# Hybrid layer: differential attention, gated recurrence and gated feed-forward, two sequences

A Trainium2 kernel in Tile, and a series of changes to it. Each change is traced through the code, then its result is given.

The kernel runs a 512-token prompt and a 1024-token sample through an RMS-normalised input projection, four differential-attention heads, four chunks of a two-direction gated recurrence, an output projection and a gated feed-forward layer. Most large matmul operands are split into a high and a low part and multiplied in two or three TensorE passes into PSUM; for the sample, the gate and up products of the feed-forward layer combine blocks by seven-product recurrences fed by `weight_parts` and `token_parts`. Vector and Scalar evacuate PSUM and, with GpSimd, prepare tiles, and intermediate results go through DRAM tiles such as `qkv`, `cat`, `xdram` and `hid`. Python generators interleaved by `advance` fix the order in which code is emitted; named rings and PSUM tags hand out slots, and the framework derives every semaphore from the recorded reads and writes. Row normalisation goes through `inv_rms_cols`, `rsqrt_cols` and `bcast_cols`, which spread per-token columns over all 128 partitions with a matmul by `onesq`.

## The inputs

The reference program's inputs, by name, type and shape:

~~~text
x_prompt: float32 [1, 512, 1024]
x_sample: float32 [1, 1024, 1024]
norm_mix: float32 [1, 1024]
w_in: float32 [1, 1024, 2560]
conv_w: float32 [1, 4, 512]
conv_b: float32 [1, 512]
w_rg: float32 [1, 2, 8, 64, 64]
b_rg: float32 [1, 2, 512]
w_ig: float32 [1, 2, 8, 64, 64]
b_ig: float32 [1, 2, 512]
lru_lambda: float32 [1, 2, 512]
lambda_q1: float32 [1, 64]
lambda_k1: float32 [1, 64]
lambda_q2: float32 [1, 64]
lambda_k2: float32 [1, 64]
subln_g: float32 [1, 128]
w_out: float32 [1, 1024, 1024]
norm_ffn: float32 [1, 1024]
w_gate: float32 [1, 1024, 2816]
w_up: float32 [1, 1024, 2816]
w_down: float32 [1, 2816, 1024]
norm_final: float32 [1024]
~~~

## The kernel

This version passes the check below. Parts that the changes do not touch are left out, as marked.

~~~python
from contextlib import ExitStack
from itertools import cycle
import numpy as np
import concourse.bass as bass
import concourse.bacc as bacc
import concourse.tile as tile
from concourse import mybir
from concourse.bass_utils import run_bass_kernel_spmd
F32 = mybir.dt.float32
F32R = mybir.dt.float32r
I32 = mybir.dt.int32
F16 = mybir.dt.float16
AF = mybir.ActivationFunctionType
ALU = mybir.AluOpType
PSUM = bass.MemoryType.PSUM
DRAM = bass.MemoryType.DRAM
P = 128
D = 1024
KC = D // P
SEQ_P = 512
SEQ_S = 1024
BLK = 512
NH = 4
DK = 64
NF = 2816 // P
NP = NF // 2
EPS = 1e-6
LAM_INIT = 0.2
HALF = (P, BLK)
GELU_C = 0.7978845608028654
GELU_A = 0.044715
TABW = 1920
SLOPES = [2.0 ** (-8.0 * (h + 1) / NH) for h in range(NH)]
C_MIX, C_FFN, C_FIN, C_CW, C_CB, C_BR, C_BI, C_LAM, C_SUB = 0, 8, 16, 24, 40, 44, 52, 60, 68
NPAR = 69
# ... lines 36 to 39 left out
YV, YF, YL, YT = 1.0, 1.5, 3.0, 1.5
GRP, LB, FINE = 1, 5, 4
ORDER = 0, 4, 1, 5, 6, 7, 2, 3
SKEW = (0, 1)
WARM = 16
YG = 0.6
POOL_X = (3,6)
POOL_P = (1, 3, 5)
POOL_S = ()
POOL_E = (0,)
POOL_Q = ()
FORMS_T = (0, 0, 0, 0)
FORMS_S = (0, 1, 1, 1, 0, 1, 1)
HP_RINGS = ("raw",) * 3 + ("pg",) * 3
def advance(main, total, *sides):
    done = 0.0
    debt = [0.0] * len(sides)
    for cost in main:
        done += cost
        for i, (gen, share, lo, hi) in enumerate(sides):
            while debt[i] < share * min(max((done / total - lo) / (hi - lo), 0.0), 1.0):
                try:
                    debt[i] += next(gen)
                except StopIteration:
                    debt[i] = float("inf")
def take(gen, n):
    for _ in range(n):
        yield next(gen)
def drain(gen):
    for _ in gen:
        pass
def build(tc, io, es):
    nc = tc.nc
    V, A, T, G = nc.vector, nc.scalar, nc.tensor, nc.gpsimd
    VG = (nc.vector, nc.gpsimd)
    def pool(stack, name, bufs=1, **kw):
        return stack.enter_context(tc.tile_pool(name=name, bufs=bufs, **kw))
    cp = pool(es, "const")
    pool(es, "edge_left").tile([P, 32], F32, name="edge_left")
    smp = pool(es, "small", 2)
    dram = pool(es, "dram", 1, space=DRAM)
    rings = {}
    es.enter_context(tc.tile_pool(name="edge", bufs=1, side="right")).tile([P, 56], F32, name="edge")
    def ring(stack, name, bufs, side="left"):
        p = pool(stack, name, bufs, side=side)
        rings[name] = lambda shape, n, dt=F32: p.tile(list(shape), dt, name=n, tag=name)
    def small(n, name, bufs=2):
        return smp.tile([P, n], F32, name=name, tag=name, bufs=bufs)
    banks = {}
    def psum(stack, **bufs):
        for name, n in bufs.items():
            banks[name] = pool(stack, "ps_" + name, n, space=PSUM)
    def bank(name, tag):
        return banks[tag].tile([P, BLK], F32, name=name, tag=tag)
    def bank2(name, shape):
        return banks["sc"].tile(shape, F32, name=name, tag="sc")
    ring(es, "raw", N_RAW)
    ring(es, "main", 17)
    ring(es, "w", 6)
    tabs = [dram.tile([P, TABW], F16, name=f"tab{h}") for h in range(NH)]
    par = cp.tile([P, NPAR], F32, name="par")
    nc.scalar.dma_start(par, io["par"])
    ident = cp.tile([P, P], F32, name="ident")
    nc.scalar.dma_start(ident, io["ident"])
    onesq = cp.tile([P, P], F32, name="onesq")
    V.memset(onesq, 1.0)
    ones = onesq[:, 0:1]
    eps = cp.tile([P, 1], F32, name="eps")
    V.memset(eps, EPS)
    mhalf = cp.tile([P, 8], F32, name="mhalf")
    V.memset(mhalf, -0.5)
    warm = cp.tile([P, 1], F32, name="warm")
    A.activation(warm, ones, AF.Exp)
    neglam = cp.tile([P, 1], F32, name="neglam")
    subg = cp.tile([P, 1], F32, name="subg")
    hb = cp.tile([P, 16], F32, name="hb")
    n4sp = cp.tile([P, 8], F32, name="n4sp")
    p4sp = cp.tile([P, 8], F32, name="p4sp")
    def split(h, l, src, eng=V):
        A.copy(h, src)
        eng.tensor_tensor(l, src, h.bitcast(F32), ALU.subtract)
    def constants():
        for i in range(2):
            w = TABW // 2
            d32 = rings["att"]([P, w], "d32")
            nc.sync.dma_start(d32, io["dist"][:, i * w:(i + 1) * w])
            for hd in range(NH):
                d16 = rings["att"]([P, w], "d16", F16)
                A.mul(d16, d32, -8.0 * SLOPES[hd])
                nc.sync.dma_start(tabs[hd][:, i * w:(i + 1) * w], d16)
        lv = rings["att"]([P, 4, DK], "lv")
        nc.sync.dma_start(lv, io["lvec"])
        pr = rings["att"]([P, 2, DK], "pr")
        V.tensor_tensor(pr, lv[:, 0:4:2], lv[:, 1:4:2], ALU.mult)
        tmp = rings["att"]([P, 8, 8], "tmp")
        sm = tmp[:, 0, 0:2]
        V.tensor_reduce(sm, pr, mybir.AxisListType.X, ALU.add)
        ex = tmp[:, 1, 0:2]
        A.activation(ex, sm, AF.Exp)
        V.scalar_tensor_tensor(neglam, ex[:, 1:2], -LAM_INIT, ex[:, 0:1], ALU.add, ALU.subtract)
        V.tensor_scalar(subg, par[:, C_SUB:C_SUB + 1], 1.0 - LAM_INIT, None, ALU.mult)
        V.tensor_scalar(hb, par[:, C_BR:C_BR + 16], 0.5, None, ALU.mult)
        lam = par[:, C_LAM:C_LAM + 8]
        mx = tmp[:, 2]
        ab = tmp[:, 3]
        V.tensor_scalar(mx, lam, -1.0, 0.0, ALU.mult, ALU.max)
        V.scalar_tensor_tensor(ab, mx, 2.0, lam, ALU.mult, ALU.add)
        u = tmp[:, 4]
        A.activation(u, ab, AF.Exp, scale=-1.0)
        s = tmp[:, 5]
        V.tensor_scalar(s, u, 2.0, None, ALU.add)
        V.reciprocal(s, s)
        V.tensor_tensor(s, s, u, ALU.mult)
        s2 = tmp[:, 6]
        V.tensor_tensor(s2, s, s, ALU.mult)
        acc = tmp[:, 7]
        V.tensor_scalar(acc, s2, 1.0 / 15, 1.0 / 13, ALU.mult, ALU.add)
        for k in (11, 9, 7, 5, 3, 1):
            V.tensor_tensor(acc, acc, s2, ALU.mult)
            V.tensor_scalar(acc, acc, 1.0 / k, None, ALU.add)
        V.tensor_tensor(acc, acc, s, ALU.mult)
        V.scalar_tensor_tensor(acc, acc, 2.0, mx, ALU.mult, ALU.add)
        V.tensor_scalar(n4sp, acc, -4.0, None, ALU.mult)
        V.tensor_scalar(p4sp, acc, 4.0, None, ALU.mult)
    plan, ahead = [], []
    def fetch(n):
        while plan and len(ahead) < n:
            key = plan.pop(0)
            r = rings["raw"]([P, KC, P], "wr")
            nc.sync.dma_start(r, io[key[0]][key[1]].rearrange("p (k m) -> p k m", k=KC))
            h = rings["w"]([P, KC, P], "wh", F32R)
            l = rings["w"]([P, KC, P], "wl", F32R)
            A.copy(h, r)
            V.tensor_tensor(l, r, h.bitcast(F32), ALU.subtract)
            ahead.append((key, (h, l)))
    def load_w(name, i):
        fetch(AHEAD + 1)
        key, w = ahead.pop(0)
        assert key == (name, i), (key, name, i)
        return w
    def mm3(out, wh, wl, ah, al, first, last, more=False):
        T.matmul(out, lhsT=wh, rhs=ah, start=first, stop=False, skip_group_check=more)
        T.matmul(out, lhsT=wh, rhs=al, start=False, stop=False, skip_group_check=more)
        T.matmul(out, lhsT=wl, rhs=ah, start=False, stop=last, skip_group_check=more)
    class Block:
        def __init__(self, name, dt=F32, ring="main"):
            self.t = [rings[ring]([P, 2, BLK], f"{name}{i}", dt) for i in range(4)]
        def __getitem__(self, c):
            return self.t[c // 2][:, c % 2]
    class Ring:
        def __init__(self, gen, n):
            self.gen, self.n, self.q = gen, n, []
        def fill(self):
            while len(self.q) <= self.n:
                self.q.append(next(self.gen, None))
        def __next__(self):
            self.fill()
            return self.q.pop(0)
    def dense(out, w, act, order=tuple(range(KC))):
        for i, k in enumerate(order):
            mm3(out, w[0][:, k], w[1][:, k], act[0][k], act[1][k], i == 0, i == KC - 1)
    def rsqrt_cols(ve, n, who="m"):
        r = small(n, f"rs{who}{n}")
        t = small(n, f"rt{who}{n}")
        G.tensor_tensor(r, ve, mhalf[:, 0:n], ALU.pow)
        G.tensor_tensor(t, r, r, ALU.mult)
        G.tensor_tensor(t, t, ve, ALU.mult)
        G.tensor_scalar(t, t, -0.5, 1.5, ALU.mult, ALU.add)
        G.tensor_tensor(r, t, r, ALU.mult)
        return r
    def bcast_cols(tag, r, c0, who="m", n=4):
        bc = bank("bc", tag)
        for i in range(n):
            dg = small(P, "dg")
            A.activation(dg, ident, AF.Copy, scale=r[:, c0 + i:c0 + i + 1])
            T.matmul(bc[:, i * P:(i + 1) * P], lhsT=onesq, rhs=dg, start=True, stop=True)
        return bc[:, 0:n * P]
    def rms_rows(tag, x):
        acc = rings["mh"](HALF, "sqa")
        A.activation(acc, x[0], AF.Square)
        for c in range(1, KC):
            sq = rings["mh"](HALF, "sq")
            A.activation(sq, x[c], AF.Square)
            V.tensor_tensor(acc, acc, sq, ALU.add)
        return inv_rms(tag, acc)
    def inv_rms_cols(tag, acc, n=4):
        ss = bank("ss", tag)
        for i in range(n):
            T.matmul(ss[:, i:i + 1], lhsT=acc[:, i * P:(i + 1) * P], rhs=ones, start=True, stop=True)
        ve = small(n, f"ve{n}")
        A.activation(ve, ss[:, 0:n], AF.Identity, scale=1.0 / D, bias=eps)
        return rsqrt_cols(ve, n)
    def inv_rms(tag, acc, n=4):
        return bcast_cols(tag, inv_rms_cols(tag, acc, n), 0, n=n)
    def chunks(dram, c, n=2):
        return dram[:, c * BLK:(c + n) * BLK].rearrange("p (c t) -> p c t", c=n)
    length = {"p": SEQ_P, "s": SEQ_S}
    qkv = {s: [dram.tile([P, n], F32, name=f"qkv{s}{i}") for i in range(12)] for s, n in length.items()}
    cat = {s: [dram.tile([P, n], F32, name=f"cat{s}{i}") for i in range(8)] for s, n in length.items()}
    acts, rows = {}, {}
    def load_block(b, other=None, xring="raw"):
        h, l = acts[b] = Block(f"xh{b}", F32R), Block(f"xl{b}", F32R)
        acc = rings["mh"](HALF, "sqa")
        pages = []
        def square(c):
            r = pages[c // 2][:, c % 2]
            sq = rings["mh"](HALF, "sq") if c else acc
            A.activation(sq, r, AF.Square)
            if c:
                V.tensor_tensor(acc, acc, sq, ALU.add)
        def load():
            i = len(pages)
            pages.append(rings[xring]([P, 2, BLK], "xc"))
            nc.sync.dma_start(pages[i], chunks(io["xt"][b], 2 * i))
        for c in range(KC):
            if c == 0 and other is not None:
                for i in range(4):
                    load()
                    if i == 0:
                        other()
            elif c % 2 == 0 and other is None:
                load()
            r = pages[c // 2][:, c % 2]
            g = par[:, C_MIX + c:C_MIX + c + 1]
            A.activation(h[c], r, AF.Copy, scale=g)
            V.scalar_tensor_tensor(l[c], r, g, h[c].bitcast(F32), ALU.mult, ALU.subtract)
            if b:
                square(c)
            yield 2.0
        if b == 0:
            for c in range(KC):
                square(c)
        r = inv_rms_cols("lru", acc)
        if b:
            yield YL
        bc = bcast_cols("lru", r, 0)
        rows[b] = rings["rows"](HALF, f"rms{b}")
        A.copy(rows[b], bc)
        yield 2.0
    def qkv_tiles(*heads):
        return [t for h in heads for t in (h, 4 + h, 8 + h)]
    def lru_tiles(*chunks):
        return [t for c in chunks for t in (12 + c, 16 + c)]
    IN_P = qkv_tiles(0, 1, 2, 3) + lru_tiles(0, 1, 2, 3)
    IN_S = sum((lru_tiles(i - 4) if i > 3 else qkv_tiles(i) for i in ORDER), [])
    def proj(s, blocks, tiles, ready):
        first = len(blocks) + GRP
        n = len(blocks) * BLK
        xr = None
        for t0 in [0] + list(range(first, len(tiles))):
            group = tiles[t0:t0 + (1 if t0 else first)]
            w, dst = {}, {}
            for m in group:
# ... lines 293 to 295 left out
                elif m >= 12:
# ... lines 297 to 299 left out
                    dst[m] = xr[:, 2:n + 2]
            def scaled(pm, m, b):
                o = slice(b * BLK, (b + 1) * BLK)
                if m in dst:
                    V.tensor_tensor(dst[m][:, o], pm, rows[blocks[b]], ALU.mult)
                else:
                    ev = rings["mh"](HALF, "ev")
                    V.tensor_tensor(ev, pm, rows[blocks[b]], ALU.mult)
                    nc.scalar.dma_start(qkv[s][m][:, o], ev)
# ... lines 309 to 323 left out
    def lru(s, ready):
# ... lines 325 to 327 left out
        for _ in range(4):
# ... lines 329 to 331 left out
            gr = rings["lh"]((P, 4, P), "gr")
            nc.sync.dma_start(gr, io["w_gates"][c].rearrange("p (k m) -> p k m", k=4))
            gh = rings["lh"]((P, 4, P), "gh", F32R)
            gl = rings["lh"]((P, 4, P), "gl", F32R)
            split(gh, gl, gr)
            xc = rings["lru"]([P, n], "xcv")
            def col(o):
                return par[:, o:o + 1]
            A.activation(xc, xr[:, 0:n], AF.Identity, scale=col(C_CW + 4 * c), bias=col(C_CB + c))
            for j in range(1, 4):
                V.scalar_tensor_tensor(xc, xr[:, j:j + n], col(C_CW + 4 * c + j), xc, ALU.mult, ALU.add)
# ... lines 343 to 348 left out
            for dirs in ((0, 1),) if n == BLK else ((0,), (1,)):
                m = len(dirs)
                def tiles(name):
                    t = rings["lru"]([P, m, n], name)
                    return t, [t[:, i] for i in range(m)]
                t2, tr = tiles("tr")
                b2, bv = tiles("ti")
                for i, d in enumerate(dirs):
                    k = 4 * d + c
                    for b in range(nb):
                        w = slice(b * BLK, (b + 1) * BLK)
                        for t, g, o in ((tr, 0, 0), (bv, 1, 8)):
                            pr = bank("pr", "lru")
                            mm3(pr, gh[:, 2 * d + g], gl[:, 2 * d + g], xh[:, w], xl[:, w], True, True)
                            A.activation(t[i][:, w], pr, AF.Tanh, scale=0.5, bias=hb[:, k + o:k + o + 1])
                            yield YG
                a2, av = tiles("a")
                for i, d in enumerate(dirs):
                    k = 4 * d + c
                    A.activation(av[i], tr[i], AF.Exp, scale=n4sp[:, k:k + 1], bias=n4sp[:, k:k + 1])
                    A.activation(tr[i], tr[i], AF.Tanh, scale=p4sp[:, k:k + 1], bias=p4sp[:, k:k + 1])
                    V.scalar_tensor_tensor(bv[i], bv[i], 1.0, xc, ALU.add, ALU.mult)
                    for b in range(nb):
                        w = slice(b * BLK, (b + 1) * BLK)
                        sq = rings["lh"](HALF, "sqg")
                        A.activation(sq, av[i][:, w], AF.Square)
                        V.scalar_tensor_tensor(tr[i][:, w], sq, 1.0, tr[i][:, w], ALU.add, ALU.mult)
                    yield 2.0 * z
                A.activation(t2, t2, AF.Sqrt, scale=0.25)
                yield 1.0 * z
                V.scalar_tensor_tensor(b2, t2, 5e-7, b2, ALU.max, ALU.mult)
                for i, d in enumerate(dirs):
                    o = slice(None, None, -1) if d else slice(None)
                    V.tensor_tensor_scan(bv[i][:, o], av[i][:, o], bv[i][:, o], 0.0, ALU.mult, ALU.add)
                hs += bv
                yield 1.9 * z * m
            V.tensor_tensor(hs[0], hs[0], hs[1], ALU.add)
            ge = rings["lru"]([P, n], "ge")
            A.activation(ge, gt, AF.Square)
            V.scalar_tensor_tensor(ge, ge, 1.0 / GELU_A, gt, ALU.add, ALU.mult)
            A.activation(ge, ge, AF.Tanh, scale=GELU_C * GELU_A)
            V.scalar_tensor_tensor(ge, ge, 1.0, gt, ALU.add, ALU.mult)
            yield 3.0 * z
            V.scalar_tensor_tensor(ge, hs[0], 0.5, ge, ALU.mult, ALU.mult)
            nc.scalar.dma_start(cat[s][4 + c], ge)
            yield 2.7 * z
    def two(n, name, dt=F32, ring="att"):
        if n == BLK:
            t = rings[ring]([P, 2, n], name, dt)
            return [t[:, 0], t[:, 1]]
        return [rings[ring]([P, n], f"{name}{m}", dt) for m in range(2)]
    def attention(s, done, vo):
        n = length[s]
        nk = n // P
        z = n / SEQ_S
        for hd in range(NH):
            while 8 + hd not in done[s]:
                yield 1.3
            tab = rings["att"]([P, TABW], "tab", F16)
            nc.sync.dma_start(tab, tabs[hd])
            def both(i, n=n, w=slice(None)):
                r = two(n, "ld", ring="main")
                for m in range(2):
                    src = qkv[s][i][m * DK:(m + 1) * DK, w]
                    nc.sync.dma_start(r[m][0:DK], src)
                    nc.sync.dma_start(r[m][DK:P], src)
                return r
            r = both(4 + hd)
            K = two(n, "kt", F32R)
            for m in range(2):
                A.copy(K[m], r[m])
                V.tensor_tensor(K[m][DK:P], r[m][DK:P], K[m][DK:P].bitcast(F32), ALU.subtract)
                yield 1.2 * z
            vr = rings[vo]([P, n], "vr")
            nc.sync.dma_start(vr, qkv[s][8 + hd])
            vh, vl = two(n, "v", F32R)
            for g in range(n // BLK):
# ... lines 426 to 453 left out
            def values(g, wh, wl):
# ... lines 455 to 464 left out
                def squares():
                    for j in range(2):
                        T.matmul(pv[:, 256 + j:257 + j], lhsT=sq[:, j * P:(j + 1) * P], rhs=ones, start=True, stop=True)
                    vg = ve[:, 2 * g:2 * g + 2]
                    zg = z0[:, 2 * g:2 * g + 2]
                    V.scalar_tensor_tensor(vg, zg, EPS, zg, ALU.mult, ALU.mult)
                    V.scalar_tensor_tensor(vg, pv[:, 256:258], 1.0 / P, vg, ALU.mult, ALU.add)
                late.append(squares)
            wt, late, prev = [], [], None
            for j in range(nk):
                if j % 4 == 0:
                    r = both(hd, BLK, slice(j * P, j * P + BLK))
                    qh, ql = two(BLK, "qh", F32R), two(BLK, "ql", F32R)
                    for m in range(2):
# ... lines 479 to 485 left out
                for m in range(2):
                    sc = sc2[:, m] if n == BLK else bank2("sc", [P, n])
                    for b in range(n // BLK):
                        w = slice(b * BLK, (b + 1) * BLK)
                        T.matmul(sc[:, w], lhsT=qh[m][:, qs], rhs=K[m][:, w], start=True, stop=False)
                        T.matmul(sc[:, w], lhsT=ql[m][:, qs], rhs=K[m][:, w], start=False, stop=True)
                    mn = small(1, "mn", 4)
                    V.tensor_tensor_reduce(out=pp[m], in0=sc, in1=tab[:, 896 - q0:896 - q0 + n], scale=-0.125,
                                           scalar=3e38, op0=ALU.add, op1=ALU.min, accum_out=mn)
                    zz = z0[:, j:j + 1] if m == 0 else small(1, "z1", 4)
                    A.activation(pp[m], pp[m], AF.Exp, scale=-1.0, bias=mn, accum_out=zz)
                    zs.append(zz)
                    if late:
                        late.pop()()
                    yield 1.5 * z
                    if prev and m == SKEW[0]:
                        yield next(prev)
                    if prev and m == SKEW[1]:
                        yield from prev
                        prev = None
                prev = weights(j, pp, zs)
            yield from prev
            yield YV
            late.pop()()
            r = rsqrt_cols(ve, nk, "a")
            yield YV * z
            for g in range(n // BLK):
                w = slice(g * BLK, (g + 1) * BLK)
                bc = bcast_cols("pv", r, 4 * g, "a")
                V.scalar_tensor_tensor(ot[:, w], ot[:, w], subg, bc, ALU.mult, ALU.mult)
                nc.scalar.dma_start(cat[s][hd][:, w], ot[:, w])
                yield 1.5
    LAST = (4, 5, 6, 7, 0, 1, 2, 3)
    def out_load(s, b, iring):
        act = Block("ih", F32R, iring), Block("il", F32R, iring)
        for c in LAST:
            r = rings["mh"](HALF, "ir")
            nc.sync.dma_start(r, cat[s][c][:, b * BLK:(b + 1) * BLK])
            split(act[0][c], act[1][c], r)
        return act
    def out_proj(acts, blocks, tags):
        sums = {}
        i = 0
        for m in range(KC):
            w = load_w("w_out", m)
            for act, g in zip(acts, blocks):
                pm = bank("po", tags[i % len(tags)])
                i += 1
                dense(pm, w, act, LAST)
                x = rings["xh"](HALF, "xh")
                nc.sync.dma_start(x, io["xt"][g][:, m * BLK:(m + 1) * BLK])
                V.tensor_tensor(x, x, pm, ALU.add)
                nc.scalar.dma_start(xdram[g][:, m * BLK:(m + 1) * BLK], x)
                sq = rings["sums"](HALF, f"sq{g}")
                A.activation(sq, x, AF.Square)
                if m:
                    V.tensor_tensor(sums[g], sums[g], sq, ALU.add)
                else:
                    sums[g] = sq
                yield 5.1
        for g in blocks:
            yield sums[g]
    xdram = [dram.tile([P, KC * BLK], F32, name=f"xd{b}") for b in range(3)]
    def norm_ffn(y, x, c, bc):
        V.scalar_tensor_tensor(y, x, par[:, C_FFN + c:C_FFN + c + 1], bc, ALU.mult, ALU.mult)
    hid = [dram.tile(list(HALF), F32, name=f"hid{f}") for f in range(NF)]
    hid_s = [[dram.tile(list(HALF), F32, name=f"hs{q}_{j}") for j in range(NP)] for q in range(7)]
    class Part:
        def __init__(self, name, ring, w):
            self.name, self.ring, self.w, self.h, self.l = name, ring, w, [], []
        def put(self, src, eng=None):
            n = 2 * BLK // self.w
            h, l = (rings[self.ring]([P, n, self.w], self.name + i, F32R) for i in "hl")
            A.copy(h, src)
            (eng or V).tensor_tensor(l, src, h.bitcast(F32), ALU.subtract)
            self.h += [h[:, q] for q in range(n)]
            self.l += [l[:, q] for q in range(n)]
    def parts_of(rs, w):
        return [Part(f"b{i}{w}", r, w) for i, r in enumerate(rs)]
    def minus(out, a, b, eng=nc.gpsimd):
        eng.tensor_tensor(out, a, b, ALU.subtract)
    def weight_parts(pooled, early=()):
        for j in range(NP):
            for name in ("w_gate", "w_up"):
                r = []
                for f in (j, j + NP):
                    r.append(rings["raw"]([P, KC, P], "wr"))
                    nc.sync.dma_start(r[-1], io[name][f].rearrange("p (k m) -> p k m", k=KC))
                a11, a12, a21, a22 = (x[:, k:k + 4] for x in r for k in (0, 4))
                s1, s2, s3 = (rings[q]((P, 4, P), f"s{i}") for i, q in enumerate(early or ("mh",) * 3))
                early = ()
                for i, src in enumerate((a11, s2, a12, s3, s1, a22, s2)):
                    if i == 1:
                        nc.gpsimd.tensor_tensor(s1, a21, a22, ALU.add)
                        minus(s2, s1, a11)
                    elif i == 3:
                        minus(s3, a11, a21)
                    elif i == 6:
                        minus(s2, a12, s2)
                    h = rings["w"]((P, 2, 4, P), "ws", F32R)
                    A.copy(h[:, 0], src)
                    (nc.gpsimd if i in pooled else V).tensor_tensor(h[:, 1], src, h[:, 0].bitcast(F32), ALU.subtract)
                    yield h[:, 0], h[:, 1]
    def product(out, w, act, first):
        for k in range(4):
            mm3(out, w[0][:, k], w[1][:, k], act.h[k], act.l[k], first and k == 0, k == 3, not first)
            if k % FINE == FINE - 1 and k < 3:
                yield 3 * FINE * act.w / 2400
    def pair_products(res, ws, acts, tag, uring, keep):
        B11, B12, B21, B22, T1, T2, T3, T4 = acts
        n = B11.w
        cost = (3 * ((4 - 1) % FINE + 1)) * n / 2400
        if keep:
            x, y, z = (bank(i, t) for i, t in zip("xyz", tag))
        else:
            xz, y = bank("xz", tag), bank("y", tag)[:, 0:n]
            x, z = xz[:, 0:n], xz[:, n:2 * n]
        u = rings[uring]([P, 2, n], "u")
        u2, u3 = u[:, 0], u[:, 1]
        e = rings["mh"]([P, 1 if keep else 2, n], "e")
        e, e2 = e[:, 0], e[:, 0 if keep else 1]
        yield from product(x, next(ws), B11, True)
        A.copy(e, x)
# ... lines 609 to 612 left out
        yield from product(x, next(ws), B21, False)
        if not keep:
            A.copy(e2, x)
        yield cost
# ... lines 617 to 626 left out
        V.tensor_tensor(u2, z, u2, ALU.add)
        res += [x if keep else e2, u2, e, u3]
        yield cost
    def gate_up(ws, acts, put, tags, rs, keep):
        n = acts[0].w
        uring, tring = rs
        for j in range(NP):
# ... lines 634 to 660 left out
    LO, HI, POOLED = range(4), range(4, KC), (2, 5)
    ALL, T0, T1 = slice(0, BLK), slice(0, BLK // 2), slice(BLK // 2, BLK)
    def low_parts():
        for f in range(NF):
            hr = rings["xh"](HALF, "hr")
            nc.sync.dma_start(hr, hid[f])
            hp = [rings["mh"](HALF, "hp", F32R) for _ in range(2)]
            split(*hp, hr)
            wr = rings["raw"]([P, KC, P], "wr")[:, 0:4]
            nc.sync.dma_start(wr, io["w_down"][f][:, 0:BLK].rearrange("p (k m) -> p k m", k=4))
            w = rings["w"]((P, 2, 4, P), "ws", F32R)
            split(w[:, 0], w[:, 1], wr, VG[f % 3 in POOL_E])
            yield (w[:, 0], w[:, 1]), hp
    def down(parts, n, acc, new):
        for i in range(n - LATE + 1):
            items = [next(parts) for _ in range(1 if i < n - LATE else LATE)]
            for m in range(4):
                for k, (w, a) in enumerate(items):
                    mm3(acc[m], w[0][:, m], w[1][:, m], *a, new and i + k == 0, i + k == n - 1, not new)
                yield 0.64 * len(items)
    ready = {"p": [], "s": []}
    def chain(*gens):
        for g in gens:
            yield from g
# ... lines 685 to 687 left out
    def w_in(tiles):
        return [("w_in", m) for m in tiles]
# ... lines 690 to 732 left out
    advance(take(p, B2), 5.1 * B2, (scan, A5 * B2 / (38 - B1), 0.0, 1.0))
    *_, sums = out_proj([ip], [0], ("aux", "pv"))
    bc = inv_rms("pv", sums)
    W = BLK // 2
    def prompt_norm():
        for i in range(4):
            raws.append(rings["ip"]([P, 2, BLK], f"yp{i}"))
            nc.sync.dma_start(raws[i], chunks(xdram[0], 2 * i))
        for i in range(4):
            for q in range(2):
                norm_ffn(raws[i][:, q], raws[i][:, q], 2 * i + q, bc)
            yield 1.0
# ... lines 745 to 752 left out
    ps.close()
    psum(ps, mm=3, sc=1, pv=1, aux=2)
    left.close()
    ring(left, "mh", M3)
    y = Block("yh", F32R), Block("yl", F32R)
    for i, r in enumerate(raws):
        split(y[0].t[i], y[1].t[i], r)
    ring(right, "att", ATT, "right")
    ring(right, "osq", 2, "right")
    ring(right, "al", AL, "right")
    for _ in range(A6):
# ... lines 764 to 766 left out
    right.close()
    ring(right, "pg", PG, "right")
    ring(right, "xh", 4, "right")
    ring(right, "sums", 3, "right")
    b11, b21, b22, t4, t1, t2, t3 = parts_of(["main"] * 4 + ["pg"] * 3, BLK)
    acts_s = [out_load("s", b, "pg") for b in range(2)]
    *_, sum0, sum1 = out_proj(acts_s, (1, 2), ("aux",))
    ys = [[rings["pg"]([P, 2, BLK], f"y{b}{i}") for i in range(4)] for b in range(2)]
    def token_parts():
        for b, sums in enumerate((sum0, sum1)):
            r = inv_rms_cols("pv", sums)
            yield YT
            bc = bcast_cols("pv", r, 0)
            for i in (0, 2, 1, 3):
                nc.sync.dma_start(ys[b][i], chunks(xdram[b + 1], 2 * i))
                for q in range(2):
                    norm_ffn(ys[b][i][:, q], ys[b][i][:, q], 2 * i + q, bc)
                yield 0.5
            if b == 0:
                for i in range(2):
                    b11.put(ys[0][i])
                    b21.put(ys[0][2 + i])
                    yield 1.0
        for i in range(2):
            lo, hi = ys[1][i], ys[1][2 + i]
            d = rings["pg"]([P, 2, BLK], "t3r")
            minus(d, hi, lo)
            t3.put(d)
            yield 1.0
            minus(lo, lo, ys[0][i])
            t1.put(lo)
            yield 1.0
            minus(lo, hi, lo)
            t2.put(lo)
            yield 1.0
            minus(ys[0][2 + i], ys[0][2 + i], lo)
            t4.put(ys[0][2 + i])
            yield 1.0
            b22.put(hi)
            yield 1.0
    sc = bank2("sc", [P, 2, BLK])
    acc = [sc[:, 0], sc[:, 1], bank("acc", "mm"), bank("acc", "mm")]
    tp = token_parts()
    advance(down(Ring(low_parts(), LOOK3), NF, acc, True), 56.0, (tp, 16.0 + 2 * YT, 0.0, A8))
    drain(tp)
    for m in LO:
        x = rings["xh"](HALF, "xh")
        nc.sync.dma_start(x, xdram[0][:, m * BLK:(m + 1) * BLK])
        V.scalar_tensor_tensor(x, acc[m], 0.5, x, ALU.mult, ALU.add)
        nc.scalar.dma_start(xdram[0][:, m * BLK:(m + 1) * BLK], x)
    def put_sample(j, four):
        f11, f12, f21, f22 = four
        t1, t2, t4 = (rings["sums"](HALF, f"ht{i}") for i in range(3))
        minus(t1, f12, f11, VG[FORMS_T[0]])
        minus(t2, f22, t1, VG[FORMS_T[1]])
        minus(f12, f22, f12, VG[FORMS_T[2]])
        minus(t4, f21, t2, VG[FORMS_T[3]])
        for q, t in enumerate((f11, f21, t2, t1, f12, f22, t4)):
            nc.scalar.dma_start(hid_s[q][j], t)
    parts = Ring(weight_parts(POOL_S), LOOK)
    parts.fill()
    drain(gate_up(parts, (b11, None, b21, b22, t1, t2, t3, t4), put_sample, (("aux", "aux", "pv"), ("mm",) * 3), ("pg", "xh"), True))
    low, high = [], []
    def low_page(j, i):
        if i == 0:
            low.append(rings["main"]([P, 2, 4, P], f"wlo{j}"))
        nc.sync.dma_start(low[j][:, i], io["w_down"][j + i * NP][:, 0:BLK].rearrange("p (k m) -> p k m", k=4))
    def high_page(j, i):
        if i == 0:
            high.append(rings["main" if j < 6 else "pg"]([P, 2, 4, P], f"whi{j}"))
        nc.sync.dma_start(high[j][:, i], io["w_down"][j + i * NP][:, BLK:D].rearrange("p (k m) -> p k m", k=4))
    xs, sums = {}, {}
    def load_x(b, i):
        xs.setdefault(b, []).append(rings["pg"]([P, 2, BLK], f"xr{b}{i}"))
        nc.sync.dma_start(xs[b][i], chunks(xdram[b], 2 * i))
    def x_chunk(b, m, tok):
        return xs[b][m // 2][:, m % 2, tok]
    def sample_loads():
        for q in range(7):
            for j in range(NP):
                if q < 2:
                    low_page(j, q)
                h = rings["mh"](HALF, "hr")
                nc.sync.dma_start(h, hid_s[q][j])
                if q == 0 and j % 2 == 0:
                    high_page(j // 2, 0)
                if q == 1 and j % 2 == 0 and j // 2 + 6 < NP:
# ... lines 854 to 859 left out
    XLOAD = [(2, 0), (2, 1), (2, 2), (2, 3), (1, 2), (1, 3)]
    def pair(ring):
        w = rings[ring]((P, 2, 4, P), "ws", F32R)
        return w[:, 0], w[:, 1]
    order = cycle(HP_RINGS)
    def page():
        return rings[next(order)]([P, 2, BLK], "hp", F32R)
# ... lines 867 to 893 left out
    def add(b, ms, acc, tok=ALL, square=False, last=False):
        for m, a in zip(ms, acc):
            y = x_chunk(b, m, tok)
            V.scalar_tensor_tensor(y, a, 0.5, y, ALU.mult, ALU.add)
            if square:
                add_square(b, m, tok)
            if last and m in POOLED:
                A.mul(y, y, par[:, C_FIN + m:C_FIN + m + 1])
    def add_square(b, m, tok):
        key = b, tok.start
        sq = rings["xh" if key in sums else "sums"](HALF, "sqd")[:, 0:tok.stop - tok.start]
        A.activation(sq, x_chunk(b, m, tok), AF.Square)
        if key in sums:
            V.tensor_tensor(sums[key], sums[key], sq, ALU.add)
        else:
            sums[key] = sq
# ... lines 910 to 927 left out
    def low_squares(tok):
        for m in LO:
            add_square(0, m, tok)
            if tok is T1 and m in POOLED:
                A.mul(x_chunk(0, m, tok), x_chunk(0, m, tok), par[:, C_FIN + m:C_FIN + m + 1])
            yield 1.0
    def set_x():
        sc = bank2("sc", [P, 2, BLK])
        return [sc[:, 0], sc[:, 1], bank("acc", "pv"), bank("acc", "aux")]
    def set_y():
        return [bank("acc", "mm") for _ in range(3)] + [bank("acc", "aux")]
# ... lines 939 to 959 left out
    X = set_x()
    drain(down(parts, NP, X, True))
    add(1, LO, X)
    Y = set_y()
# ... lines 964 to 967 left out
    Z = set_y()
# ... lines 969 to 979 left out
    Z = [t[:, T0] for t in set_y()]
# ... lines 981 to 984 left out
    X = [t[:, T1] for t in set_x()]
# ... lines 986 to 990 left out
_SHAPES = [("xt", (3, P, KC * BLK)), ("par", (P, NPAR)), ("ident", (P, P)),
# ... lines 992 to 994 left out
def kernel(**inputs):
    i = {k: np.asarray(v) for k, v in inputs.items()}
    c = np.ascontiguousarray
    def fmajor(x):
        return x.reshape(-1, BLK, KC, P).transpose(0, 3, 2, 1).reshape(-1, P, KC * BLK)
    def wtiles(w, n):
        return c(w.reshape(KC, P, n, P).transpose(2, 1, 0, 3).reshape(n, P, KC * P))
    def cols(v):
        return v.reshape(-1, P).T
# ... lines 1004 to 1026 left out
    io = {n: nc.dram_tensor(n, s, F32, kind="ExternalInput").ap() for n, s in _SHAPES}
    io["out"] = nc.dram_tensor("out", (3, P, KC * BLK), F32, kind="ExternalOutput").ap()
# ... lines 1029 to 1034 left out
~~~

## The check

Each version is built for the chip and then run in the instruction-level simulator with its race detector on. The run must end, and the outputs must be finite and agree with the reference within bounds. A version can fail by a data race (a PSUM bank conflict among them), a semaphore race, a deadlock, NaN or inf, wrong values, a read of memory that it has not written, or a refusal by the build. The simulator fills memory that was never written with NaN and refuses most reads of bytes that still belong to an earlier tile. Tile gives a tile its slot at its first write; tiles of one tag take their slots in the order in which the code first writes them, while other ready work may be reordered; a deadlock over slots is found when the kernel is built.

## Change 1, to the kernel above

~~~diff
--- before.py
+++ after.py
@@ -211,7 +211,7 @@
         bc = bank("bc", tag)
         for i in range(n):
             dg = small(P, "dg")
-            A.activation(dg, ident, AF.Copy, scale=r[:, c0 + i:c0 + i + 1])
+            V.tensor_scalar(dg, ident, r[:, c0 + i:c0 + i + 1], 0.375, ALU.mult, ALU.mult)
             T.matmul(bc[:, i * P:(i + 1) * P], lhsT=onesq, rhs=dg, start=True, stop=True)
         return bc[:, 0:n * P]
     def rms_rows(tag, x):
@@ -227,7 +227,7 @@
         for i in range(n):
             T.matmul(ss[:, i:i + 1], lhsT=acc[:, i * P:(i + 1) * P], rhs=ones, start=True, stop=True)
         ve = small(n, f"ve{n}")
-        A.activation(ve, ss[:, 0:n], AF.Identity, scale=1.0 / D, bias=eps)
+        V.tensor_scalar(ve, ss[:, 0:n], 1.0 / D, EPS, ALU.mult, ALU.add)
         return rsqrt_cols(ve, n)
     def inv_rms(tag, acc, n=4):
         return bcast_cols(tag, inv_rms_cols(tag, acc, n), 0, n=n)
~~~

The change builds `dg` in `bcast_cols` with a Vector multiply by the column of `r` and by 0.375, and computes `ve` in `inv_rms_cols` on Vector instead of Scalar. Two things are to be checked: whether `bc` carries the factor that `rows`, `norm_ffn` and `attention` expect, and whether `ve` equals the mean square plus `EPS` when `rsqrt_cols` reads it.

`V.tensor_scalar(dg, ident, r[:, c0 + i:c0 + i + 1], 0.375, ALU.mult, ALU.mult)` leaves `dg` with 0.375 times `r` on its diagonal and zeros elsewhere. The matmul with `lhsT=onesq` sums the 128 rows, so every partition of `bc[:, i * P:(i + 1) * P]` receives 0.375 times the token's value in `r`.

The users apply that value as it stands. `load_block` copies `bc` into `rows[b]`, and `scaled` multiplies `pm` by it, so queries and keys each come out at 0.375 and their products at 0.140625 before the Exp. `norm_ffn` multiplies by a gain from `par` and by `bc`; `attention` multiplies `ot` by `subg`, which holds only the factor `1.0 - LAM_INIT` and a gain, and by `bc`. None of these lines carries 8/3 to restore the factor.

For `ve`, the Vector line computes `ss` times 1/1024 plus 1e-6 from one PSUM source after its matmuls, the same value that the activation gave. So `r` is right and `bc` is not, and prompt and sample both pass through these normalisations with wrong scales.

Verdict: it gives wrong values.

Result: the version gave wrong values.

~~~text
output 0 (1, 512, 1024): relative error 9.157e-01 (under 2e-2 is asked for); farthest at (0, 324, 254): -0.39069628715515137 for 31.67292022705078
output 1 (1, 1024, 1024): relative error 9.158e-01 (under 2e-2 is asked for); farthest at (0, 113, 974): -4.0527753829956055 for -39.1104621887207
~~~

## Change 2, to the kernel above

This one passes the check and is taken as given; a later change starts from it.

~~~diff
--- before.py
+++ after.py
@@ -70,7 +70,7 @@
         pass
 def build(tc, io, es):
     nc = tc.nc
-    V, A, T, G = nc.vector, nc.scalar, nc.tensor, nc.gpsimd
+    V, A, T = nc.vector, nc.scalar, nc.tensor
     VG = (nc.vector, nc.gpsimd)
     def pool(stack, name, bufs=1, **kw):
         return stack.enter_context(tc.tile_pool(name=name, bufs=bufs, **kw))
@@ -104,10 +104,6 @@
     onesq = cp.tile([P, P], F32, name="onesq")
     V.memset(onesq, 1.0)
     ones = onesq[:, 0:1]
-    eps = cp.tile([P, 1], F32, name="eps")
-    V.memset(eps, EPS)
-    mhalf = cp.tile([P, 8], F32, name="mhalf")
-    V.memset(mhalf, -0.5)
     warm = cp.tile([P, 1], F32, name="warm")
     A.activation(warm, ones, AF.Exp)
     neglam = cp.tile([P, 1], F32, name="neglam")
@@ -201,17 +197,18 @@
     def rsqrt_cols(ve, n, who="m"):
         r = small(n, f"rs{who}{n}")
         t = small(n, f"rt{who}{n}")
-        G.tensor_tensor(r, ve, mhalf[:, 0:n], ALU.pow)
-        G.tensor_tensor(t, r, r, ALU.mult)
-        G.tensor_tensor(t, t, ve, ALU.mult)
-        G.tensor_scalar(t, t, -0.5, 1.5, ALU.mult, ALU.add)
-        G.tensor_tensor(r, t, r, ALU.mult)
+        V.tensor_scalar(t.bitcast(I32), ve.bitcast(I32), 1, None, ALU.arith_shift_right)
+        V.tensor_scalar(r.bitcast(I32), t.bitcast(I32), -1.0, float(0x5F375A00), ALU.mult, ALU.add)
+        for _ in range(3):
+            V.tensor_tensor(t, r, r, ALU.mult)
+            V.scalar_tensor_tensor(t, t, -0.5, ve, ALU.mult, ALU.mult)
+            V.scalar_tensor_tensor(r, t, 1.5, r, ALU.add, ALU.mult)
         return r
     def bcast_cols(tag, r, c0, who="m", n=4):
         bc = bank("bc", tag)
         for i in range(n):
             dg = small(P, "dg")
-            A.activation(dg, ident, AF.Copy, scale=r[:, c0 + i:c0 + i + 1])
+            V.tensor_scalar(dg, ident, r[:, c0 + i:c0 + i + 1], None, ALU.mult)
             T.matmul(bc[:, i * P:(i + 1) * P], lhsT=onesq, rhs=dg, start=True, stop=True)
         return bc[:, 0:n * P]
     def rms_rows(tag, x):
@@ -227,7 +224,7 @@
         for i in range(n):
             T.matmul(ss[:, i:i + 1], lhsT=acc[:, i * P:(i + 1) * P], rhs=ones, start=True, stop=True)
         ve = small(n, f"ve{n}")
-        A.activation(ve, ss[:, 0:n], AF.Identity, scale=1.0 / D, bias=eps)
+        V.tensor_scalar(ve, ss[:, 0:n], 1.0 / D, EPS, ALU.mult, ALU.add)
         return rsqrt_cols(ve, n)
     def inv_rms(tag, acc, n=4):
         return bcast_cols(tag, inv_rms_cols(tag, acc, n), 0, n=n)
@@ -374,9 +371,10 @@
                         A.activation(sq, av[i][:, w], AF.Square)
                         V.scalar_tensor_tensor(tr[i][:, w], sq, 1.0, tr[i][:, w], ALU.add, ALU.mult)
                     yield 2.0 * z
+                V.tensor_scalar(t2, t2, 1e-12, None, ALU.max)
                 A.activation(t2, t2, AF.Sqrt, scale=0.25)
                 yield 1.0 * z
-                V.scalar_tensor_tensor(b2, t2, 5e-7, b2, ALU.max, ALU.mult)
+                V.tensor_tensor(b2, b2, t2, ALU.mult)
                 for i, d in enumerate(dirs):
                     o = slice(None, None, -1) if d else slice(None)
                     V.tensor_tensor_scan(bv[i][:, o], av[i][:, o], bv[i][:, o], 0.0, ALU.mult, ALU.add)
@@ -572,11 +570,10 @@
                     r.append(rings["raw"]([P, KC, P], "wr"))
                     nc.sync.dma_start(r[-1], io[name][f].rearrange("p (k m) -> p k m", k=KC))
                 a11, a12, a21, a22 = (x[:, k:k + 4] for x in r for k in (0, 4))
-                s1, s2, s3 = (rings[q]((P, 4, P), f"s{i}") for i, q in enumerate(early or ("mh",) * 3))
-                early = ()
+                s1, s2, s3 = (rings["mh"]((P, 4, P), f"s{i}") for i in range(3))
                 for i, src in enumerate((a11, s2, a12, s3, s1, a22, s2)):
                     if i == 1:
-                        nc.gpsimd.tensor_tensor(s1, a21, a22, ALU.add)
+                        V.tensor_tensor(s1, a21, a22, ALU.add)
                         minus(s2, s1, a11)
                     elif i == 3:
                         minus(s3, a11, a21)
@@ -584,7 +581,7 @@
                         minus(s2, a12, s2)
                     h = rings["w"]((P, 2, 4, P), "ws", F32R)
                     A.copy(h[:, 0], src)
-                    (nc.gpsimd if i in pooled else V).tensor_tensor(h[:, 1], src, h[:, 0].bitcast(F32), ALU.subtract)
+                    V.tensor_tensor(h[:, 1], src, h[:, 0].bitcast(F32), ALU.subtract)
                     yield h[:, 0], h[:, 1]
     def product(out, w, act, first):
         for k in range(4):
~~~

## Change 3, on top of change 2

~~~diff
--- before.py
+++ after.py
@@ -570,10 +570,11 @@
                     r.append(rings["raw"]([P, KC, P], "wr"))
                     nc.sync.dma_start(r[-1], io[name][f].rearrange("p (k m) -> p k m", k=KC))
                 a11, a12, a21, a22 = (x[:, k:k + 4] for x in r for k in (0, 4))
-                s1, s2, s3 = (rings["mh"]((P, 4, P), f"s{i}") for i in range(3))
+                s1, s2, s3 = (rings[q]((P, 4, P), f"s{i}") for i, q in enumerate(early or ("mh",) * 3))
+                early = ()
                 for i, src in enumerate((a11, s2, a12, s3, s1, a22, s2)):
                     if i == 1:
-                        V.tensor_tensor(s1, a21, a22, ALU.add)
+                        nc.gpsimd.tensor_tensor(s1, a21, a22, ALU.add)
                         minus(s2, s1, a11)
                     elif i == 3:
                         minus(s3, a11, a21)
@@ -581,7 +582,7 @@
                         minus(s2, a12, s2)
                     h = rings["w"]((P, 2, 4, P), "ws", F32R)
                     A.copy(h[:, 0], src)
-                    V.tensor_tensor(h[:, 1], src, h[:, 0].bitcast(F32), ALU.subtract)
+                    (nc.gpsimd if i in pooled else V).tensor_tensor(h[:, 1], src, h[:, 0].bitcast(F32), ALU.subtract)
                     yield h[:, 0], h[:, 1]
     def product(out, w, act, first):
         for k in range(4):
~~~

The change lets `weight_parts` take its first `s1`, `s2`, `s3` from the rings named in `early`, and returns the `s1` sum and the `pooled` residuals to GpSimd. Two things are to be checked: whether the `early` rings have slots for these tiles when they are first written, and whether each GpSimd result is ordered before its readers and before `s2` is rewritten.

`early` becomes `()` in the first pass, `w_gate` at `j` 0, so its rings are asked for at most one set of three tiles per call, and every later pass uses `mh`. The printed caller `weight_parts(POOL_S)` passes no `early`. With the diff, `weight_parts` reads line for line as in the kernel at the top, which builds. The version it starts from replaces operations elsewhere but requests the same ring tiles: `rsqrt_cols` two smalls, `bcast_cols` one `dg` per column, `inv_rms_cols` one `ve`, the clamp of `t2` in place. Every ring therefore sees that kernel's sequence of first writes and readers, and the slots suffice.

The GpSimd sum writes `s1`, and `minus(s2, s1, a11)` reads it on GpSimd. The framework records reads and writes per tile and adds the waits. At `i == 1` the copy waits for `s2`, and a pooled residual waits for the Scalar write of `h[:, 0]`. At `i == 6`, `minus(s2, a12, s2)` waits for both readers from `i == 1`, then rewrites `s2` element by element. All GpSimd operands lie in SBUF rings, none in PSUM.

Verdict: it passes the check.

Result: the version passed the check.

## Change 4, to the kernel above

~~~diff
--- before.py
+++ after.py
@@ -235,6 +235,7 @@
         return dram[:, c * BLK:(c + n) * BLK].rearrange("p (c t) -> p c t", c=n)
     length = {"p": SEQ_P, "s": SEQ_S}
     qkv = {s: [dram.tile([P, n], F32, name=f"qkv{s}{i}") for i in range(12)] for s, n in length.items()}
+    rowd = [dram.tile([SEQ_S // P, P], F32, name=f"row{i}") for i in range(NH - 1)]
     cat = {s: [dram.tile([P, n], F32, name=f"cat{s}{i}") for i in range(8)] for s, n in length.items()}
     acts, rows = {}, {}
     def load_block(b, other=None, xring="raw"):
@@ -509,6 +510,20 @@
             late.pop()()
             r = rsqrt_cols(ve, nk, "a")
             yield YV * z
+            if s == "s" and hd < NH - 1:
+                pt = bank("rt", "pv")
+                T.transpose(pt[0:nk, 0:P], r, ident)
+                rr = rings["osq"]([P, 256], "osq")[0:nk, 0:P]
+                A.mul(rr, pt[0:nk, 0:P], 0.375)
+                nc.sync.dma_start(rowd[hd], rr)
+                yield 0.5
+                row = rings["att"]([P, n], "row")
+                nc.sync.dma_start(row, rowd[hd].rearrange("a b -> (a b)").partition_broadcast(P))
+                yield 4.0
+                V.scalar_tensor_tensor(ot, ot, subg, row, ALU.mult, ALU.mult)
+                nc.scalar.dma_start(cat[s][hd], ot)
+                yield 1.5
+                continue
             for g in range(n // BLK):
                 w = slice(g * BLK, (g + 1) * BLK)
                 bc = bcast_cols("pv", r, 4 * g, "a")
@@ -516,6 +531,7 @@
                 nc.scalar.dma_start(cat[s][hd][:, w], ot[:, w])
                 yield 1.5
     LAST = (4, 5, 6, 7, 0, 1, 2, 3)
+    PAIRS = (0, 1, 4, 5, 2, 3, 6, 7)
     def out_load(s, b, iring):
         act = Block("ih", F32R, iring), Block("il", F32R, iring)
         for c in LAST:
~~~

The change sends `r` of the first three sample heads through a transpose, a multiply by 0.375 and the DRAM tile `rowd`, then normalises `ot` with the broadcast `row`. Two things are to be checked: whether `row` holds for every token the factor that `bcast_cols` would supply, and whether `rt`, `rr` and `row` get slots in `pv`, `osq` and `att` without a circular wait.

`T.transpose(pt[0:nk, 0:P], r, ident)`, with `nk` 8, puts column j of `r` into row j. `rowd[hd]` is 8 by 128, so its flattened index j·128 + p is the token order in which `bcast_cols` fills `bc`. The layout is right, but `A.mul(rr, pt[0:nk, 0:P], 0.375)` scales every element, and the broadcast `row` carries 0.375 times `r`. `V.scalar_tensor_tensor(ot, ot, subg, row, ALU.mult, ALU.mult)` applies besides `row` only `subg`, the gain times 0.8, so nothing restores the factor.

For slots, `rt` asks for the tag `pv`, as `bc` would, and its reader `A.mul` follows at once. `rr` is read by the store to `rowd`, and the reload waits for that store because `rowd` is a tracked tile. When `row` asks for `att`, the score loop has emitted every reader of `tab`, an `att` tile, so a slot frees without `row`. No circle closes.

Heads 0, 1 and 2 of the sample therefore enter `cat` at 0.375 of their value, and `out_load` feeds them to `w_out`. The test `s == "s"` spares the prompt; the sample's output is wrong.

Verdict: it gives wrong values.

Result: the version gave wrong values.

~~~text
output 0 (1, 512, 1024): relative error 5.579e-06 (under 2e-2 is asked for); farthest at (0, 380, 561): 14.161761283874512 for 14.161503791809082
output 1 (1, 1024, 1024): relative error 6.330e-01 (under 2e-2 is asked for); farthest at (0, 839, 442): -17.373897552490234 for 7.272021770477295
~~~

## Change 5, on top of change 3

~~~diff
--- before.py
+++ after.py
@@ -776,7 +776,6 @@
             yield YT
             bc = bcast_cols("pv", r, 0)
             for i in (0, 2, 1, 3):
-                nc.sync.dma_start(ys[b][i], chunks(xdram[b + 1], 2 * i))
                 for q in range(2):
                     norm_ffn(ys[b][i][:, q], ys[b][i][:, q], 2 * i + q, bc)
                 yield 0.5
@@ -786,21 +785,20 @@
                     b21.put(ys[0][2 + i])
                     yield 1.0
         for i in range(2):
-            lo, hi = ys[1][i], ys[1][2 + i]
-            d = rings["pg"]([P, 2, BLK], "t3r")
-            minus(d, hi, lo)
-            t3.put(d)
+            lo0, hi0, lo1, hi1 = ys[0][i], ys[0][2 + i], ys[1][i], ys[1][2 + i]
+            b22.put(hi1)
             yield 1.0
-            minus(lo, lo, ys[0][i])
-            t1.put(lo)
+            minus(lo0, lo1, lo0)
+            t1.put(lo0)
             yield 1.0
-            minus(lo, hi, lo)
-            t2.put(lo)
+            minus(lo1, hi1, lo1)
+            t3.put(lo1)
             yield 1.0
-            minus(ys[0][2 + i], ys[0][2 + i], lo)
-            t4.put(ys[0][2 + i])
+            minus(hi1, hi1, lo0)
+            t2.put(hi1)
             yield 1.0
-            b22.put(hi)
+            minus(hi0, hi0, hi1)
+            t4.put(hi0)
             yield 1.0
     sc = bank2("sc", [P, 2, BLK])
     acc = [sc[:, 0], sc[:, 1], bank("acc", "mm"), bank("acc", "mm")]
~~~

The change removes the load of `ys[b][i]` from `xdram` in `token_parts` and forms the five second-block parts in place, in a new order without the tile `d`. Two things are to be checked: whether every `ys` tile is written before `norm_ffn` reads it, and whether each in-place `minus` leaves `t1`, `t2`, `t3`, `t4` and `b22` the operands their definitions require.

The list `ys` only calls `rings["pg"]`, which writes nothing. In `token_parts` the deleted `nc.sync.dma_start(ys[b][i], chunks(xdram[b + 1], 2 * i))` was what filled each tile. The first instruction to touch one is now `norm_ffn` at `b` 0, `i` 0, `q` 0, with `ys[0][0][:, 0]` as both its output and its input `x`. A slot comes with the first write, which is this same instruction, so it reads bytes that no instruction wrote for this tile. The ring `pg` has just carried the sixteen `ih` and `il` pages of `out_load`, four of each for two blocks, so the bytes read may still belong to such a page.

The in-place algebra holds. `b22.put(hi1)` copies `hi1` first; then `lo0` becomes lo1 − lo0 for `t1`, `lo1` becomes hi1 − lo1 for `t3`, `hi1` becomes hi1 − t1 for `t2`, and `hi0` becomes hi0 − t2 for `t4`. `b11` and `b21` were put earlier, in the pass with `b == 0`.

The read of `ys[0][0]` comes before any of these, and the simulator refuses it. A chip would normalise leftover bytes in place of the residual stream.

Verdict: it reads memory that it has not written, or goes out of bounds.

Result: the version read memory that it had not written, or went out of bounds.

~~~text
RuntimeError: Attempt to read data for sbuf tensor y00_8716 (id: 1269) accessed memory that's potentially conflicting with
  - il2_8096 (line 85, 
~~~

## Change 6, to the kernel above

~~~diff
--- before.py
+++ after.py
@@ -227,7 +227,7 @@
         for i in range(n):
             T.matmul(ss[:, i:i + 1], lhsT=acc[:, i * P:(i + 1) * P], rhs=ones, start=True, stop=True)
         ve = small(n, f"ve{n}")
-        A.activation(ve, ss[:, 0:n], AF.Identity, scale=1.0 / D, bias=eps)
+        V.tensor_scalar(ve, ss[:, 0:n], 1.0 / D, EPS, ALU.mult, ALU.add)
         return rsqrt_cols(ve, n)
     def inv_rms(tag, acc, n=4):
         return bcast_cols(tag, inv_rms_cols(tag, acc, n), 0, n=n)
~~~

The change computes `ve` in `inv_rms_cols` with a Vector multiply and add by immediates, in place of a Scalar activation with the `eps` tile as bias. Two things are to be checked: whether `ve` still equals the sum over `D` plus `EPS` in every column, and whether the Vector read of `ss` is ordered after its matmuls and before the bank is reused.

The loop in `inv_rms_cols` issues `n` matmuls, one into each `ss[:, i:i + 1]`, each with `start=True, stop=True`. The Trainium skill's PSUM page states that such a start clears the written-bits of the bank and not its data, so a later column leaves the earlier sums readable. The new line takes `ss[:, 0:n]` whole, multiplies by `1.0 / D`, exactly 2^-10, and adds 1e-6 in fp32. The removed activation multiplied by the same scale and added `eps`, a tile filled with `EPS`. Every column of `ve` is thus the sum over 1024 plus `EPS`.

The Vector instruction has one PSUM source and immediates as scalars, and Vector may read PSUM. The framework makes it wait for all `n` matmuls, since it reads what they wrote. `ss` gives up its bank only after this reader; `bcast_cols` takes `bc` from the same tag afterwards, and the read of `ss` needs nothing from `bc`, so a tag with one bank cannot close a circle. `rsqrt_cols` reads `ve` on GpSimd behind the recorded write.

Verdict: it passes the check.

Result: the version passed the check.
